# A change to a kernel

A Trainium2 kernel in Tile. Each change is traced through the code before it is run; then its result is given, and at the end why.

## The inputs

From the reference program:

~~~python
D_MODEL = 1024
BATCH = 1
SEQ = 1024
DEPTH = 1
CHUNK = 64
MIX_WIDTH = D_MODEL
RET_WIDTH = MIX_WIDTH // 2
RWKV_WIDTH = MIX_WIDTH - RET_WIDTH
RET_HEADS = 4
RET_HEAD_DIM = RET_WIDTH // RET_HEADS
RWKV_HEAD_DIM = 64
RWKV_HEADS = RWKV_WIDTH // RWKV_HEAD_DIM
DECAY_LORA = 64
AAA_LORA = 64
GATE_LORA = 128
RWKV_COLS = 3 * RWKV_WIDTH + DECAY_LORA + AAA_LORA + GATE_LORA
IN_COLS = 4 * RET_WIDTH + RWKV_COLS
N_GROUPS = 4
EXPERTS_PER_GROUP = 8
N_EXPERTS = N_GROUPS * EXPERTS_PER_GROUP
TOP_K = 2
D_EXPERT = 512
MOE_BLOCK = 128
ROPE_BASE = 10000.0
NORM_EPS = 1e-6
RET_GN_EPS = 1e-5
RWKV_GN_EPS = 64e-5
MLA_HEADS = 8
MLA_Q_LORA = 256
MLA_KV_LORA = 128
MLA_NOPE_DIM = 64
MLA_ROPE_DIM = 32
MLA_V_DIM = 64
ROPE_THETA = 10000.0
Q_BLOCK = 128
SC_DIM = 256
SC_WIDTH = 3
SSD_HEADS = 4
SSD_HEAD_DIM = 64
SSD_GROUPS = 2
SSD_STATE = 128
SSD_CONV_WIDTH = 4
SSD_CHUNK = 128
FFN_DIM = 2816
FFN_CONV_WIDTH = 3
MLA_QK_DIM = MLA_NOPE_DIM + MLA_ROPE_DIM
D_IN = sum(IN_WIDTHS)
def setup_inputs(seed=0):
    out = dict(first_inputs(seed))
    for name, value in second_inputs(seed + 1).items():
        if name != "x":
            out[name + "_2"] = value
    return out
def setup_inputs(seed=0):
    import zlib
    import numpy as np
    out = dict(_drawn_inputs(seed))
    spreads = {}
    factors = {'rwkv_k_k': 2.984,
     'b_route_group': 3.036,
     'norm_mix_post_2': 3.482,
     'norm_ffn_pre_2': 3.415,
     'norm_ffn_post_2': 17.771,
     'mla_q_norm_2': 8.0,
     'mla_kv_norm_2': 8.0,
     'ssd_conv_b_2': 3.513,
     'ssd_d_2': 49.375,
     'ssd_norm_2': 23.698,
     'ffn_conv_b_2': 3.478}
    for name, (base, spread) in spreads.items():
        noise = np.random.default_rng([zlib.crc32(name.encode()), seed]).standard_normal(out[name].shape)
        drawn = base * np.exp(spread * noise) if base else spread * noise
        out[name] = __import__('jax').numpy.asarray(drawn.astype(out[name].dtype))
    for name, factor in factors.items():
        out[name] = (out[name] * factor).astype(out[name].dtype)
    return out
~~~

## The kernel

This version passes the check below. Parts that the changes do not touch are left out, as marked.

~~~python
import math
from contextlib import ExitStack
import numpy as np
import concourse.bacc as bacc
import concourse.bass as bass
import concourse.tile as tile
from concourse import mybir
from concourse.bass_utils import run_bass_kernel_spmd
from concourse.masks import make_identity
F32 = mybir.dt.float32
F32R = mybir.dt.float32r
BF = mybir.dt.bfloat16
I32 = mybir.dt.int32
AF = mybir.ActivationFunctionType
OP = mybir.AluOpType
AX = mybir.AxisListType
PSUM = bass.MemoryType.PSUM
P = 128
D = 1024
S = 1024
NT = S // P
# ... lines 22 to 24 left out
    K.nc.gpsimd.tensor_tensor(out, x, K.mhalf.to_broadcast(list(x.shape)), op=OP.pow)
# ... lines 26 to 29 left out
class Scope:
    def __init__(self, tc, side="left"):
        self.tc, self.side, self.ctx = tc, side, ExitStack()
    def __call__(self, name, bufs=1, space=None):
        kw = dict(space=space) if space is not None else dict(side=self.side)
        return self.ctx.enter_context(self.tc.tile_pool(name=name, bufs=bufs, **kw))
    def close(self):
        self.ctx.close()
class Stream:
    def __init__(self, pool, items, depth, name, dt=F32):
        self.pool, self.items, self.depth, self.name, self.dt = pool, items, depth, name, dt
        self.tiles, self.n = [], 0
    def ahead(self, n):
        while len(self.tiles) < min(n, len(self.items)):
            shape, fill = self.items[len(self.tiles)]
            t = self.pool.tile(shape, self.dt, name=self.name, bufs=self.depth)
            fill(t)
            self.tiles.append(t)
    def get(self):
        self.ahead(self.n + self.depth)
        t = self.tiles[self.n]
        self.n += 1
        return t
    def take(self, n):
        self.ahead(self.n + n)
        self.n += n
        return self.tiles[self.n - n:self.n]
class Ring:
# ... lines 58 to 62 left out
    def tile(self, shape, dt, name, bufs):
        p, n = self.slots[self.n % bufs]
        self.n += 1
        return p.tile(shape, dt, name=name, bufs=n)
    def tiles(self, kinds, dt, bufs):
# ... lines 68 to 70 left out
def host1(i):
# ... lines 72 to 77 left out
    cols = lambda v: np.asarray(v).reshape(-1, P).T
# ... lines 79 to 101 left out
        same = m // 64 == c // 64
# ... lines 103 to 122 left out
def host2(i):
# ... lines 124 to 141 left out
    cols = lambda v: np.asarray(v).reshape(-1, P).T
# ... lines 143 to 146 left out
    o["pos"] = np.ascontiguousarray(f["positions"].reshape(NT, P).T)
    o["invf"] = np.broadcast_to((np.float32(1.0) / np.float32(10000.0) ** (
        np.arange(0, 32, 2, dtype=np.float32) / np.float32(32)))[None], (P, 16)).astype(np.float32)
    o["ssd_row"] = np.concatenate([f["ssd_dt_bias"], f["ssd_a_log"], f["ssd_d"]], axis=1)
    o["mix_post"], o["ffn_post"] = f["norm_mix_post"], f["norm_ffn_post"]
    o["w2_out"] = f["w_out"][0]
    o["ffn_up"] = np.ascontiguousarray(f["ffn_w_up"][0].reshape(8, P, 2 * FB, P).transpose(2, 1, 0, 3)).reshape(2 * FB, P, 1024)
    o["ffn_down"] = f["ffn_w_down"][0]
    return o
HD, C = 64, 64
NB, NJ = 2, 2
NC = NB * NJ
E05 = math.exp(-0.5)
RET_EPS, RWKV_EPS, EPS = 1e-5, 64e-5, 1e-6
PC = {"g1": 0, "mu": 8, "w0": 22, "a0": 26, "kk": 30, "ka": 34, "rk": 38}
NPC = 42
def row_scale(K, pool, sums, n, eps, name, engine=None):
    m = pool.tile(list(sums.shape), F32, name=name + "_m")
    (engine or K.nc.vector).tensor_scalar(m, sums, 1.0 / n, eps, op0=OP.mult, op1=OP.add)
    r = pool.tile(list(sums.shape), F32, name=name + "_r")
    rsqrt(K, r, m)
    return r
def split_in(nc, pool, raw, bufs, name="w"):
    hi = pool.tile(list(raw.shape), F32R, name=name + "hi", bufs=bufs)
    lo = raw.bitcast(F32R)
    nc.scalar.activation(hi, raw, AF.Copy)
    nc.vector.tensor_sub(lo, raw, hi.bitcast(F32))
    return hi, lo
def split_w(nc, pool, raw, bufs, name="w"):
    hi = pool.tile(list(raw.shape), F32R, name=name + "hi", bufs=bufs)
    lo = pool.tile(list(raw.shape), F32R, name=name + "lo", bufs=bufs)
    nc.scalar.activation(hi, raw, AF.Copy)
    nc.vector.tensor_sub(lo, raw, hi.bitcast(F32))
    return hi, lo
def row_sums(nc, pool, rows, name="ss", junk="junk", bufs=1):
    ss = pool.tile([P, len(rows)], F32, name=name)
    for i, x in enumerate(rows):
        nc.scalar.activation(pool.tile([P, D], F32, name=junk, bufs=bufs), x, AF.Square, accum_out=ss[:, i:i + 1])
    return ss
def normed_T(nc, tc, K, load, gains, xhi, xlo, pool, ps, G=2, between=lambda q: None, scales=None, xbufs=4,
             names=("junk", "xn"), behind=None, halves=False):
    V = nc.vector
    scales = scales or (lambda rows: row_scale(K, pool, row_sums(nc, pool, rows, junk=names[0], bufs=xbufs if names[0] == names[1] else 1), D, EPS, "nr"))
    for q in range(NT // G):
        with ExitStack() as ctx:
            if q and behind:
                ctx.enter_context(tc.issue_after(behind[-1].ins))
            rows = load(range(G * q, G * q + G))
        with ExitStack() as ctx:
            if halves and 2 * q == NT // G:
                ctx.enter_context(tc.issue_after(part.ins))
            r = scales(rows)
        xn = []
        for i in range(G):
            y = pool.tile([P, D], F32, name=names[1], bufs=xbufs)
            if i % 2 and q > halves:
                nc.scalar.activation(y, rows[i], AF.Copy, scale=r[:, i:i + 1])
            else:
                V.tensor_scalar(y, rows[i], r[:, i:i + 1], None, op0=OP.mult)
            xn.append(y)
        between(q)
        s = slice(q * G * P, (q + 1) * G * P)
        for k0 in range(0, 8, 4 // G):
            p = ps.tile([P, 4 // G, G * P], F32, name="tr")
            for j in range(4 // G):
                k = k0 + j
                for i in range(G):
                    nc.tensor.transpose(p[:, j, i * 128:(i + 1) * 128], xn[i][:, k * 128:(k + 1) * 128], K.ident)
            for j in range(4 // G):
                k = k0 + j
# ... lines 217 to 232 stand in the diff
        if t:
            then(t - 1)
    then(t)
PRI = 200
class Halves:
    def __init__(self, pool):
        self.bank, self.n = pool.tile([P, 2, 256], F32, name="halves"), 0
    def tile(self, shape, dt, name):
        self.n += 1
        t = self.bank[:, self.n % 2, 0:math.prod(shape[1:])]
        ax = "abc"[:len(shape) - 1]
        return t.rearrange("p (%s) -> p %s" % (" ".join(ax), " ".join(ax)), **dict(zip(ax, shape[1:])))
def mixers1(tc, K, a, mixd, after):
    nc = tc.nc
    V, A, G = nc.vector, nc.scalar, nc.gpsimd
    s_c, s_x, s_w = Scope(tc), Scope(tc), Scope(tc, "right")
    posted = []
    cp = s_c("m1c")
    pc = cp.tile([P, NPC], F32, name="pc")
    nc.sync.dma_start(pc, a["pc"])
    xp = s_w("m1x")
    xhi = xp.tile([P, 8, S], F32R, name="xhi")
    xlo = xp.tile([P, 8, S], F32R, name="xlo")
    ww = s_w("m1w", 2)
    op_ = s_w("m1o", 2)
    pj = s_x("m1pj", 2, PSUM)
    def group_rows(g):
        return [i + NB * g + b for i in (4, 8, 0) for b in range(NB)]
    first = [(12, 0)] + [(b, 0) for b in group_rows(0)]
    later = [[(13, 0), (12, 1)] + [(b, 1) for b in group_rows(0)] + [(13, 1)]]
    for g in range(1, 4 // NB):
        later.append([(b, hf) for hf in range(2) for b in group_rows(g)])
    items = []
    for b, _ in first + sum(later, []):
        items.append(([P, 1024], lambda t, b=b: nc.sync.dma_start(t, a["w_rwkv"][b])))
    for h in range(4):
        for i in range(4):
            items.append(([P, 1024], lambda t, h=h, i=i: nc.sync.dma_start(t, a["w_ret"][h, :, i * 1024:(i + 1) * 1024])))
    ws = Stream(ww, items, 2, "w1")
    with tc.tile_pool(name="m1n", bufs=2) as np_, tc.tile_pool(name="m1p", bufs=2, space=PSUM) as ps:
        def load(t):
            x = np_.tile([P, D], F32, name="x", bufs=8)
            nc.sync.dma_start(x, a["x"][t * P:(t + 1) * P])
            return x
        normed_T(nc, tc, K, lambda ts: [load(t) for t in ts], pc[:, 0:8], xhi, xlo, np_, ps, between=lambda q: ws.ahead(2), halves=True)
    def col(name, i):
        return pc[:, PC[name] + i:PC[name] + i + 1]
    def const(name, shape, src):
        t = cp.tile(shape, F32, name=name)
        nc.sync.dma_start(t, a[src])
        return t
    gnb = const("gnb", [P, 4, HD], "rwkv_gn")
    par = const("par", [P, 2], "parity")
    dc = cp.tile([P, 14 + 16], F32, name="dc")
    mu0 = PC["mu"]
    V.tensor_scalar(dc[:, 0:14], pc[:, mu0:mu0 + 14], -1.0, 1.0, op0=OP.mult, op1=OP.add)
    V.tensor_scalar(dc[:, 14:22], pc[:, PC["w0"]:PC["w0"] + 8], 0.5, None, op0=OP.mult)
    V.tensor_scalar(dc[:, 26:30], pc[:, PC["ka"]:PC["ka"] + 4], 0.5, None, op0=OP.mult)
    V.tensor_scalar(dc[:, 22:26], dc[:, 26:30], -1.0, 1.0, op0=OP.mult, op1=OP.add)
    hones = cp.tile([P, 2], F32, name="hones")
    G.memset(hones, 0.0)
    G.memset(hones[0:64, 0:1], 1.0)
    G.memset(hones[64:128, 1:2], 1.0)
    reset = cp.tile([P, NC, C], F32, name="reset")
    G.memset(reset, 1.0)
    G.memset(reset[:, :, 0:1], 0.0)
    gmask = cp.tile([P, 2, C], F32, name="gmask")
# ... lines 300 to 316 left out
    def rows_of(b, hf):
# ... lines 318 to 320 left out
        for k in range(8):
            mm3(nc, p, hi[:, k * 128:(k + 1) * 128], lo[:, k * 128:(k + 1) * 128],
                xhi[:, k, s], xlo[:, k, s], k == 0, k == 7)
        o = op_.tile([P, 512], F32, name="rkv")
        A.activation(o, p, AF.Copy, scale=dc[:, b:b + 1])
# ... lines 326 to 330 left out
        if b == 12:
            A.activation(o[0:64], o[0:64], AF.Tanh)
        if b == 13:
            A.activation(o, o, AF.Tanh, scale=0.5)
# ... lines 335 to 353 left out
    def retention(h):
        w = [split_w(nc, ww, ws.get(), 4) for _ in range(4)]
# ... lines 356 to 361 left out
        for t in range(NT):
# ... lines 363 to 369 left out
            for k in range(8):
                hi, lo = w[k // 2]
                cs = slice((k % 2) * 512, (k % 2 + 1) * 512)
                mm3(nc, p, xhi[:, k, ts_], xlo[:, k, ts_], hi[:, cs], lo[:, cs], k == 0, k == 7)
# ... lines 374 to 379 left out
            A.activation(vh, p[:, 256:384], AF.Copy, scale=rd[:, 4 + h:5 + h])
            th = rp.tile([P, P], F32, name="th", bufs=1)
            A.activation(th, p[:, 384:512], AF.Tanh, scale=0.5)
# ... lines 383 to 387 left out
            for j in range(2):
                nc.tensor.transpose(pt[:, j, :], rq[:, j].rearrange("p b d -> p (b d)"), K.ident)
            qkT = rp.tile([P, 2, P], F32, name="qkT")
            A.activation(qkT, pt, AF.Copy)
            pa = rps.tile([P, P], F32, name="rps")
            nc.tensor.matmul(pa, qkT[:, 1, :], qkT[:, 0, :], start=True, stop=True)
            am = rp.tile([P, P], F32, name="am", bufs=1)
            V.tensor_mul(am, pa, rm)
            po = rps.tile([P, 2, P], F32, name="rps")
            nc.tensor.matmul(po[:, 0], am, vh, start=True, stop=(t == 0))
            if t:
                nc.tensor.matmul(po[:, 0], qkT[:, 0, :], Sp, start=False, stop=True)
            if t < NT - 1:
                nc.tensor.matmul(po[:, 1], rq[:, 1].rearrange("p b d -> p (b d)"), vh, start=True, stop=True)
            A.activation(yh[:, i, :], po[:, 0], AF.Copy, scale=rd[:, h:h + 1])
            if t < NT - 1:
                Sn = rp.tile([P, P], F32, name="Sr")
                if t:
                    V.scalar_tensor_tensor(Sn, Sp, g128, po[:, 1], op0=OP.mult, op1=OP.add)
                else:
                    V.tensor_copy(Sn, po[:, 1])
                Sp = Sn
            st = rp.tile([P, 6], F32, name="st6")
            V.bn_stats(st, yh[:, i, :])
            V.bn_aggr(mv[:, i, :], st)
            if i == NH - 1:
                m = rp.tile([P, NH], F32, name="rvm")
                V.tensor_scalar(m, mv[:, :, 1], RET_EPS, 4.0, op0=OP.add, op1=OP.mult)
                rs = rp.tile([P, NH], F32, name="rvr")
                rsqrt(K, rs, m)
                G.tensor_tensor(gh, gh, rg[:, None, :].to_broadcast([P, NH, P]), op=OP.mult)
                for j in range(NH):
                    V.tensor_scalar(yh[:, j, :], yh[:, j, :], mv[:, j, 0:1], rs[:, j:j + 1], op0=OP.subtract, op1=OP.mult)
                G.tensor_tensor(yh, yh, gh, op=OP.mult)
                p = rps.tile([P, NH, P], F32, name="rps")
                for j in range(NH):
                    nc.tensor.transpose(p[:, j], yh[:, j], K.ident)
                A.activation(yh, p, AF.Copy)
                G.dma_start(mixd[h, :, (t + 1 - NH) * P:(t + 1) * P], yh.rearrange("p t c -> p (t c)"))
            yield
    lp = s_x("m1l", 3)
    tp = s_x("m1t", 1)
    pg = s_x("m1pg", 2, PSUM)
    pi = Halves(s_x("m1pi", 1, PSUM))
    pch = s_x("m1pc", 1, PSUM)
    W, T = NC * C, NJ * C
    TC = cp.tile([P, 16, 32], F32, name="TC")
    Xd = cp.tile([P, 16, 32], F32, name="Xd")
    G.memset(TC, 0.0)
    def factors(g, q, lup):
        T5 = lambda name, bufs=1: tp.tile([P, NB, T], F32, name=name, bufs=bufs)
        ts_ = slice(q * T, (q + 1) * T)
        c4 = lambda x: x.rearrange("p b (j t) -> p (b j) t", j=NJ)
        flat = lambda x: x.rearrange("p b t -> p (b t)")
        v, r, k = tp.tile([P, NC, 2, C], F32, name="v"), T5("r"), T5("k")
        wa = tp.tile([P, T], F32, name="wa")
        for b, x in ((8, v), (0, r), (4, k)):
            b += NB * g
            if x is v:
                nc.sync.dma_start(v.rearrange("p (b j) x t -> p b (j x t)", j=NJ),
                                  vd[b - 8:b - 8 + NB, :, 2 * q * T:2 * (q + 1) * T].rearrange("b p t -> p b t"))
            else:
                nc.sync.dma_start(x, rkvd[b:b + NB, :, ts_].rearrange("b p t -> p b t"))
        nc.sync.dma_start(wa, rkvd[12, :, ts_])
        UV = lp.tile([P, NC, 2, C], F32, name="UV")
        vt = lp.tile([P, NC, C], F32, name="vt")
        p = pg.tile([P, NC, 128], F32, name="pg")
        for c in range(NC):
            nc.tensor.transpose(p[:, c, :], v[:, c].rearrange("p x t -> p (x t)"), K.ident)
        A.activation(UV[64:128, :, 0, :], p[64:128, :, 0:64], AF.Copy)
        A.activation(UV[0:64, :, 1, :], p[0:64, :, 64:128], AF.Copy)
# ... lines 459 to 472 stand in the diff
        G.memset(eL[:, :, 0:1], 1.0)
        A.activation(eL[:, :, 1:C + 1], c4(L), AF.Exp)
        A.activation(L, L, AF.Exp, scale=-1.0)
        d = T5("d")
        for b in range(NB):
            A.activation(d[:, b], k[:, b], AF.Square, scale=col("kk", NB * g + b))
        p = pg.tile([P, NB, 2], F32, name="pg")
        for b in range(NB):
            nc.tensor.matmul(p[:, b, :], d[:, b], hones, start=True, stop=True)
        ssm = tp.tile([P, NB, 2], F32, name="ssm")
        V.tensor_scalar(ssm, p, 1e-24, None, op0=OP.max)
        rinv = tp.tile([P, NB, 2], F32, name="rinv")
        rsqrt(K, rinv, ssm)
        rb = T5("d")
        A.activation(rb.rearrange("p b (h d) -> p (b h) d", d=64),
                     rinv.rearrange("p b h -> p (b h)")[:, :, None].to_broadcast([P, 2 * NB, 64]), AF.Copy)
        p = pg.tile([P, NB, T], F32, name="pg")
        for b in range(NB):
            nc.tensor.transpose(p[:, b], rb[:, b], K.ident)
        kp, kk = T5("kp"), T5("kk")
        for b in range(NB):
            hp = NB * g + b
            A.activation(kp[:, b], tha[:, b], AF.Identity, scale=dc[:, 26 + hp:27 + hp], bias=dc[:, 22 + hp:23 + hp])
            V.scalar_tensor_tensor(kk[:, b], k[:, b], col("kk", hp), p[:, b], op0=OP.mult, op1=OP.mult)
        G.tensor_tensor(kp, kp, k, op=OP.mult)
        AR = lp.tile([P, NC, 2, C], F32, name="AR")
        V.scalar_tensor_tensor(AR[:, :, 0, :], c4(kk), -1.0, eL[:, :, 0:C], op0=OP.mult, op1=OP.mult)
        G.tensor_tensor(AR[:, :, 1, :], c4(r), eL[:, :, 1:C + 1], op=OP.mult)
        for b in range(NB):
            V.scalar_tensor_tensor(r[:, b], r[:, b], col("rk", NB * g + b), kp[:, b], op0=OP.mult, op1=OP.mult)
        p = pg.tile([P, NC], F32, name="pg")
        for c in range(NC):
            for h in range(2):
                nc.tensor.matmul(p[hs[h], c:c + 1], c4(r)[hs[h], c], K.ones_col[hs[h]], start=True, stop=True)
        bon = lp.tile([P, NC], F32, name="bon")
        V.tensor_copy(bon, p)
        V.scalar_tensor_tensor(kk, tha, 1.0, kk, op0=OP.add, op1=OP.mult)
        BK = tp.tile([P, NC, 2, C], F32, name="BK")
        for h in range(2):
            V.scalar_tensor_tensor(BK[hs[h], :, h, :], c4(kk)[hs[h]], 0.5, c4(L)[hs[h]], op0=OP.mult, op1=OP.mult)
            G.tensor_tensor(BK[hs[h], :, 1 - h, :], c4(kp)[hs[h]], c4(L)[hs[h]], op=OP.mult)
        dC = lp.tile([P, NB, NJ], F32, name="dC")
        G.tensor_copy(dC.rearrange("p b j -> p (b j)"), eL[:, :, C])
        GR = lp.tile([P, NC, 2, 2, C], F32, name="GR")
        ps2 = [pg.tile([P, NC, 128], F32, name="pg") for _ in range(2)]
        for c in range(NC):
            for h in range(2):
                nc.tensor.matmul(ps2[h][:, c, :], BK[hs[h], c], AR[hs[h], c], start=True, stop=True)
        for h in range(2):
            V.tensor_tensor(GR[:, :, h].rearrange("p c r t -> p c (r t)"), ps2[h],
                            gmask.rearrange("p r t -> p (r t)")[:, None, :].to_broadcast([P, NC, 128]), op=OP.mult)
        p = pg.tile([P, NC, C], F32, name="pg")
        for c in range(NC):
            for h in range(2):
                o = hs[1 - h]
                nc.tensor.matmul(p[hs[h], c, :], GR[o, c, h, 0, :], UV[o, c, h, :], start=True, stop=True)
        gv = lp.tile([P, NC, C], F32, name="gv", bufs=2)
        A.activation(gv, p, AF.Copy)
        BKt = lp.tile([P, NC, 128], F32, name="BKt", bufs=2)
        p = pg.tile([P, NC, 128], F32, name="pg")
        for c in range(NC):
            nc.tensor.transpose(p[:, c, :], BK[:, c], K.ident)
        A.activation(BKt, p, AF.Copy)
        return dict(AR=AR, GR=GR, dC=dC, BKt=BKt, UV=UV, vt=vt, bon=bon, gv=gv)
    Q = [slice(32 * q, 32 * q + 32) for q in range(4)]
    hs = [slice(64 * h, 64 * h + 64) for h in range(2)]
    def inverse(f):
# ... lines 540 to 602 left out
    def chain(f, XT, S0):
# ... lines 604 to 615 left out
        for j in range(NJ):
            zs = gv[:, j]
            if not none or j:
                for b in range(NB):
                    A.activation(Sd[:, j, b], St[j][:, b], AF.Copy, scale=f["dC"][:, b, j:j + 1])
                z = pch.tile([P, NB, C], F32, name="ch")
                for b in range(NB):
                    for h in range(2):
                        nc.tensor.matmul(z[hs[h], b], f["AR"][hs[h], b * NJ + j, 0, :], St[j][hs[h], b, :],
# ... lines 625 to 627 left out
            for b in range(NB):
                for h in range(2):
                    nc.tensor.matmul(u[hs[h], b], XT[hs[h], b * NJ + j, :], gv[hs[h], j, b], start=True, stop=True)
            V.tensor_copy(UV[hs[0], j, :, 0], u[hs[0]])
            A.activation(UV[hs[1], j, :, 1], u[hs[1]], AF.Copy)
            s = pch.tile([P, NB, C], F32, name="ch")
            for b in range(NB):
                for h in range(2):
                    c = b * NJ + j
                    nc.tensor.matmul(s[hs[h], b], f["BKt"][:, c, 64 * h:64 * h + 64], f["UV"][:, c, h, :],
# ... lines 638 to 645 left out
    def post(g, q, f, lup, St):
        ts_ = slice(q * T, (q + 1) * T)
        sg = tp.tile([P, T], F32, name="sg")
        nc.sync.dma_start(sg, rkvd[13, :, ts_])
        yp = pg.tile([P, NC, C], F32, name="pg")
        for c in range(NC):
            b, j = divmod(c, NJ)
            for h in range(2):
                nc.tensor.matmul(yp[hs[h], c, :], f["AR"][hs[h], c, 1, :], St[j][hs[h], b, :], start=(c == 0), stop=False,
                                 skip_group_check=True)
        for c in range(NC):
            for h in range(2):
                nc.tensor.matmul(yp[hs[h], c, :], f["GR"][:, c, h, 1, :], f["UV"][:, c, h, :], start=False, stop=(c == NC - 1),
                                 skip_group_check=True)
        m = lp.tile([P, NC], F32, name="ym")
        V.tensor_reduce(m, yp, axis=AX.X, op=OP.add)
# ... lines 662 to 667 left out
        V.tensor_reduce(vr, sq, axis=AX.X, op=OP.add)
# ... lines 669 to 676 left out
        for b in range(NB):
            for h in range(2):
                for j in range(NJ):
                    nc.tensor.matmul(gp[hs[j], b, h], lup[:, b, 256 + 64 * h:320 + 64 * h], sg[:, j * C:(j + 1) * C],
# ... lines 681 to 684 left out
        for b in range(NB):
            nc.tensor.transpose(p[:, b].rearrange("p h t -> p (h t)"),
                                y[:, b * NJ:(b + 1) * NJ].rearrange("p j d -> p (j d)"), K.ident)
        V.tensor_mul(gt, p, gt)
        b = 4 + NB * g
        for j in range(NJ):
            t0 = q * T + j * C
            nc.sync.dma_start(mixd[b:b + NB, :, t0:t0 + C].rearrange("b (h d) t -> d b h t", h=2), gt[hs[j]])
    NQ, NG = S // T, 4 // NB
    NS = NG * NQ
    lups, fs = {}, {}
    def dense():
        for g, todo in enumerate(later):
            for n, (b, hf) in enumerate(todo):
# ... lines 699 to 701 left out
        for h in range(4):
            for _ in retention(h):
                yield NS
        s_w.close()
        for _ in after(pj, posted):
            yield NS
    def stage1(s):
        g, q = divmod(s, NQ)
        if q == 0:
            lup = lp.tile([P, NB, 384], F32, name="lup", bufs=2)
            for b in range(NB):
                hp = NB * g + b
                nc.sync.dma_start(lup[:, b, 0:256], a["lora_up"][hp])
                nc.sync.dma_start(lup[:, b, 256:384], a["g_up"][:, hp * 128:(hp + 1) * 128])
            lups[g] = lup
# ... lines 717 to 741 left out
    for _ in work:
# ... lines 743 to 747 left out
class Out1:
    def __init__(self, tc, K, a, mixd):
        self.tc, self.K, self.a, self.mixd = tc, K, a, mixd
# ... lines 751 to 765 left out
    def product(self, t, pp, name):
# ... lines 767 to 774 left out
        hi, lo = self.mp.tiles([([P, 8, P], "mhi"), ([P, 8, P], "mlo")], F32R, len(self.mp.slots))
# ... lines 776 to 789 left out
    def rest(self, xnd, xd, lg, wst):
        tc, nc, K, a = self.tc, self.tc.nc, self.K, self.a
        V, A, G = nc.vector, nc.scalar, nc.gpsimd
        self.wst = wst
        with ExitStack() as ctx:
# ... lines 795 to 812 left out
            def route(t):
                h = self.h[t]
                xT = rp.tile([P, 8, P], F32, name="xT")
                for q in range(2):
                    p = tr.tile([P, 4, P], F32, name="tr")
                    for i in range(4):
                        k = 4 * q + i
                        nc.tensor.transpose(p[:, i, :], h[:, k * P:(k + 1) * P], K.ident)
# ... lines 821 to 834 left out
            for t in range(OUT_EARLY, NT):
                for _ in self.product(t, pp, "po"):
# ... lines 837 to 861 left out
    st.engine = nc.sync
# ... lines 863 to 871 left out
def moe(tc, K, a, xn, lg, w12, yd, wst, s_m, then):
# ... lines 873 to 876 left out
    rt = ctx.enter_context(tc.tile_pool(name="rt", bufs=1, side="right"))
    rps = ctx.enter_context(tc.tile_pool(name="rps", bufs=2, space=PSUM))
    V = nc.vector
# ... lines 880 to 886 left out
        V.tensor_reduce(mx, src, axis=AX.X, op=OP.max)
# ... lines 888 to 891 left out
        V.tensor_reduce(m, e, axis=AX.X, op=OP.max)
# ... lines 893 to 907 left out
    for k, oh in enumerate((oh1, oh2)):
# ... lines 909 to 911 left out
    C = tl([NT, NE], "C", BF)
# ... lines 913 to 948 left out
        V.tensor_scalar(f, pt, 0.0, 8192.0, op0=OP.is_equal, op1=OP.mult)
        V.scalar_tensor_tensor(out_s, pt, -1.0, f, op0=OP.add, op1=OP.add)
        return V.tensor_scalar(out_g, out_s, 1, None, op0=OP.logical_shift_right)
# ... lines 952 to 958 left out
        V.tensor_reduce(gs, ge, axis=AX.X, op=OP.add)
# ... lines 960 to 962 left out
        V.tensor_scalar(wsum, e2, 1.0, None, op0=OP.add)
# ... lines 964 to 967 left out
    V.tensor_reduce(mx, cnt, axis=AX.X, op=OP.max)
    over_i = K.keep.tile([P, 1], I32, name="over_i")
    V.tensor_scalar(over_i, mx, float(SLOTS), None, op0=OP.is_gt)
# ... lines 971 to 974 left out
    ps = xctx.enter_context(tc.tile_pool(name="mps", bufs=2, space=PSUM))
    chain, chained = [], [False]
    class Expert:
# ... lines 978 to 991 left out
        def split(self, w, c):
# ... lines 993 to 996 left out
            hi, lo = (t[:, 0:n] for t in spl.tiles([([P, 1024], "mhi"), ([P, 1024], "mlo")], F32R, len(spl.slots)))
# ... lines 998 to 1004 left out
        def xT(self):
            hi, lo = self.x = [act.tile([P, 7, SLOTS], F32R, name="x" + n) for n in ("hi", "lo")]
            for q in range(2):
                p = ps.tile([P, 4, SLOTS], F32, name="mtr")
                for k in range(4):
                    nc.tensor.transpose(p[:, k, :], self.xg[:, 4 * q + k::8], K.ident[:SLOTS, :SLOTS])
# ... lines 1011 to 1018 left out
        def product(self, w, c):
            if w == "g" and c == 0:
                self.o = {"g": ps.tile([SLOTS, 512], F32, name="pg"), "u": ps.tile([SLOTS, 512], F32, name="pu")}
            o, (xhi, xlo) = self.o[w], self.x
            hi, lo = self.split(w, c)
            for j in range(2):
# ... lines 1025 to 1028 left out
                mm3(nc, o, xhi[:, k, :], xlo[:, k, :], hi[:, j * 512:(j + 1) * 512],
# ... lines 1030 to 1035 left out
        def hT(self):
            p = ps.tile([P, 4, SLOTS], F32, name="mtr")
            for k in range(4):
                nc.tensor.transpose(p[:, k, :], self.h[:, k::4], K.ident[:SLOTS, :SLOTS])
            hhi, hlo = self.hs = [act.tile([P, 7, SLOTS], F32R, name="x" + n)[:, 0:4] if self.last else
# ... lines 1041 to 1044 left out
        def down(self, k):
            if k == 0:
                if self.last:
                    self.y = [ps.tile([SLOTS, 512], F32, name=n) for n in ("pg", "pu")]
                else:
                    py = ps.tile([SLOTS, 1024], F32, name="py", bufs=1)
                    self.py, self.y = py, [py[:, c * 512:(c + 1) * 512] for c in range(2)]
            hi, lo = self.split("d", k)
            for c in range(2):
                mm3(nc, self.y[c], self.hs[0][:, k, :], self.hs[1][:, k, :],
# ... lines 1055 to 1087 left out
    wst.engine = nc.gpsimd
    with tc.issue_after(g.ins):
        wst.ahead(AHEAD + 2)
    wst.engine = nc.sync
    E[0].xT()
    E[0].whole()
    for e, x in enumerate(E):
# ... lines 1095 to 1126 left out
    for i, s in enumerate(scat):
# ... lines 1128 to 1131 left out
    then()
    over = nc.values_load(over_i[0:1, 0:1], min_val=0, max_val=1)
    with tc.If(over > 0):
# ... lines 1135 to 1138 left out
        ps = ctx.enter_context(tc.tile_pool(name="ops", bufs=1, space=PSUM))
        so = act.tile([P, NE, MORE], I32, name="so")
        go = act.tile([P, NE, MORE], I32, name="go")
        for b in range(1, MORE + 1):
            slot_table(b, act, ps, so[:, :, b - 1], go[:, :, b - 1])
# ... lines 1144 to 1150 left out
        V.tensor_reduce(nbs, nbf, axis=AX.X, op=OP.add)
# ... lines 1152 to 1171 left out
def pi_parts(n, bits=8):
    out, rest = [], TWO_PI
    for _ in range(n - 1):
# ... lines 1175 to 1179 left out
def rope_table(nc, K, a, pool, ps, c0, c1, t):
    V, A = nc.vector, nc.scalar
# ... lines 1182 to 1187 left out
    T = lambda name: pool.tile([P, NT, 16], F32, name=name)
    ang, n, r, c = T("ang"), T("rn"), T("rr"), T("rc")
    V.tensor_tensor(ang, pf[:, :, None].to_broadcast([P, NT, 16]), inv[:, None, :].to_broadcast([P, NT, 16]), op=OP.mult)
    V.tensor_scalar(n, ang, 1.0 / TWO_PI, None, op0=OP.mult)
    V.tensor_scalar(n, n, 12582912.0, None, op0=OP.add)
    V.tensor_scalar(n, n, 12582912.0, None, op0=OP.subtract)
# ... lines 1194 to 1208 left out
    for q in range(2):
        p = ps.tile([P, 512], F32, name="tr")
        for i in range(4):
            nc.tensor.transpose(p[:, i * P:(i + 1) * P], t[:, 4 * q + i, :], K.ident)
# ... lines 1213 to 1215 left out
    V = nc.vector
# ... lines 1217 to 1219 left out
    V.tensor_scalar(s, e, 2.0, None, op0=OP.add)
# ... lines 1221 to 1228 left out
    V.tensor_scalar(e, x, 0.0, None, op0=OP.max)
    V.scalar_tensor_tensor(out, q, 2.0, e, op0=OP.mult, op1=OP.add)
ROWS = 4
def first_loads(tc, a, xd, pc):
# ... lines 1233 to 1238 left out
    s_r = Scope(tc, "right")
    raw = s_r("m2fr")
    ws = []
    for k in range(8):
        w, g = raw.tile([P, 452], F32, name="wt%d" % k), pc[:, k:k + 1]
        nc.sync.dma_start(w, a["w2_tm"][:, k * 452:(k + 1) * 452])
        hi, lo = hl[k]
        nc.scalar.activation(hi, w, AF.Copy, scale=g)
        nc.vector.scalar_tensor_tensor(lo, w, g, hi.bitcast(F32), op0=OP.mult, op1=OP.subtract)
        ws.append((hi, lo))
    s_r.close()
    tc.nc.sync.dma_start(fg, a["final_gain"].to_broadcast([P, D]))
    for t in range(ROWS):
        tc.nc.sync.dma_start(h[t], xd[t * P:(t + 1) * P])
    return ws, fg, h, s
def block2(tc, K, a, w12, yd, xd, out, wt, fg, h, s_f):
    nc = tc.nc
    V, A, G = nc.vector, nc.scalar, nc.gpsimd
    s_c = Scope(tc)
    cp = s_c("m2c")
    pc = K.pc2
    srow = cp.tile([P, 3, 4], F32, name="srow")
    half = cp.tile([P, 30], F32, name="half")
    V.tensor_scalar(half, pc[:, QC["cw"]:QC["cw"] + 30], 0.5, None, op0=OP.mult)
    s_q, s_x, s_t = Scope(tc), Scope(tc), Scope(tc)
    qp = s_q("m2q")
    cs = qp.tile([P, 2, S], F32, name="cs")
    G.memset(cs[0:64, 0], 1.0)
    G.memset(cs[64:128, 1], 1.0)
    yss = qp.tile([P, NT], F32, name="yss")
    xp = s_x("m2x")
    xhi = xp.tile([P, 8, S], F32R, name="xhi")
    xlo = xp.tile([P, 8, S], F32R, name="xlo")
    wraw = s_x("m2wr")
    ws = Stream(wraw, [([P, 1024], lambda t, b=b: nc.sync.dma_start(t, a["w2_cm"][b])) for b in range(14)], 2, "wc")
    wspl = Ring(wraw, 1)
    pk = s_x("m2pk", 3, PSUM)
    pj = s_t("m2pj", 3, PSUM)
    up = s_t("m2ut")
    tm0 = up.tile([P, NT, 452], F32, name="tm0")
    ssq = up.tile([P, NT, 2], F32, name="ssq")
    w0 = wt
    ss1 = cp.tile([P, NT], F32, name="ss1")
    with tc.tile_pool(name="m2n", bufs=2) as np_, tc.tile_pool(name="m2np", bufs=2, space=PSUM) as ps:
        def rows(t):
            y = [np_.tile([P, D], F32, name="y%d" % k, bufs=4) for k in range(2)]
            src = yd[t * 256:(t + 1) * 256].rearrange("(p k) d -> p k d", k=2)
            for k in range(2):
                nc.sync.dma_start(y[k], src[:, k])
            if t < ROWS:
                x = h[t]
            else:
                x = np_.tile([P, D], F32, name="h", bufs=NT - ROWS)
                nc.sync.dma_start(x, xd[t * P:(t + 1) * P])
            for k in range(2):
                with ExitStack() as held:
                    if t == 1 and k:
                        held.enter_context(tc.issue_after(K.scaled.ins))
                    V.scalar_tensor_tensor(x, y[k], w12[:, t, k:k + 1], x, op0=OP.mult, op1=OP.add)
            junk = lambda: np_.tile([P, D], F32, name="junk", bufs=1)
            A.activation(junk(), x, AF.Square, accum_out=ss1[:, t:t + 1])
            u = x if t else y[0]
            V.tensor_tensor(u, x, fg, op=OP.mult)
            ss2 = np_.tile([P, 1], F32, name="ss2")
            A.activation(junk(), u, AF.Square, accum_out=ss2)
            G.dma_start(xd[t * P:(t + 1) * P], u)
            m = np_.tile([P, 1], F32, name="m12")
            V.tensor_scalar(m, ss1[:, t:t + 1], EPS / D, EPS * EPS, op0=OP.mult, op1=OP.add)
# ... lines 1307 to 1313 stand in the diff
            for k in range(8):
                mm3(nc, p, xhi[:, k, ts_], xlo[:, k, ts_], *w0[k], k == 0, k == 7)
            A.activation(tm0[:, t], p, AF.Copy)
            A.activation(p[:, 0:256], tm0[:, t, 0:256], AF.Square, accum_out=ssq[:, t, 0:1])
# ... lines 1318 to 1324 stand in the diff
    s_v = Scope(tc, "right")
    y_cs = s_v("m2v").tile([P, 4, S], F32, name="y_cs")
    y_cv, y_sd = y_cs[:, 0:2], y_cs[:, 2:4]
    ty = s_v("m2y").tile([P, 4 * S], F32, name="tm_y")
    tm = ty[:, 0:NT * 452].rearrange("p (t c) -> p t c", c=452)
    y_at = ty.rearrange("p (k s) -> p k s", k=4)
    s_s = Scope(tc, "right")
    zz = y_sd
    sp = s_s("m2s")
    s_w = Scope(tc, "right")
    xbc = [sp.tile([P, S], F32, name="xbc%d" % i) for i in range(6)]
    V.tensor_scalar(ssq[:, :, 0], ssq[:, :, 0], 0.5, None, op0=OP.mult)
    rl = row_scale(K, up, ssq, 128, EPS, "rl")
    V.tensor_copy(tm[:, :, 384:452], tm0[:, :, 384:452])
    for t in range(NT):
        V.tensor_scalar(tm[:, t, 0:256], tm0[:, t, 0:256], rl[:, t, 0:1], None, op0=OP.mult)
        V.tensor_scalar(tm[:, t, 256:384], tm0[:, t, 256:384], rl[:, t, 1:2], None, op0=OP.mult)
    s_t.close()
    wspl.add(s_w("m2ws"), 1)
    up = s_x("m2u", 2)
    pj = pk
    def block():
        w = ws.get()
        wk = w.rearrange("p (k c) -> p k c", k=8)
        G.tensor_tensor(wk, wk, pc[:, 0:8, None].to_broadcast([P, 8, P]), op=OP.mult)
        hi, lo = wspl.tiles([([P, 1024], "wchi"), ([P, 1024], "wclo")], F32R, 2)
        A.activation(hi, w, AF.Copy)
        V.tensor_sub(lo, w, hi.bitcast(F32))
        for hf in range(2):
            p = pj.tile([P, 512], F32, name="pj")
            for k in range(8):
                mm3(nc, p, hi[:, k * P:(k + 1) * P], lo[:, k * P:(k + 1) * P],
                    xhi[:, k, hf * 512:(hf + 1) * 512], xlo[:, k, hf * 512:(hf + 1) * 512], k == 0, k == 7)
            yield p
    ones = sp.tile([P, P], F32, name="ones")
    V.memset(ones, 1.0)
    tri = sp.tile([P, P], F32, name="tri")
    G.affine_select(tri, ones, pattern=[[1, P]], compare_op=OP.is_ge, fill=0.0, base=0, channel_multiplier=-1)
    aft = sp.tile([P, P], F32, name="aft")
    G.affine_select(aft, ones, pattern=[[-1, P]], compare_op=OP.is_gt, fill=0.0, base=0, channel_multiplier=1)
    dt = sp.tile([P, NT, 4], F32, name="dt")
    adt = sp.tile([P, NT, 4], F32, name="adt")
    ae = sp.tile([P, 4], F32, name="ae")
    dec = sp.tile([P, 3, NT, 4], F32, name="dec")
    def decays(ps):
        V.tensor_tensor(adt, tm[:, :, 448:452], srow[:, 0:1, :].to_broadcast([P, NT, 4]), op=OP.add)
        softplus(nc, xbc[4][:, 0:16 * NT].rearrange("p (i t h) -> p i t h", i=4, t=NT), dt, adt)
        A.activation(ae, srow[:, 1, :], AF.Exp)
        V.scalar_tensor_tensor(adt, dt, -1.0, ae[:, None, :].to_broadcast([P, NT, 4]), op0=OP.mult, op1=OP.mult)
        p = ps.tile([P, 512], F32, name="tr")[:, 0:12 * NT].rearrange("p (i c) -> p i c", i=3)
        for i, m in enumerate((tri, aft, ones)):
            nc.tensor.matmul(p[:, i, :], m, adt.rearrange("p t h -> p (t h)"), start=True, stop=True)
        A.activation(dec.rearrange("p i t h -> p i (t h)"), p, AF.Exp)
    def padded():
        u = up.tile([P, S + 4], F32, name="cu")
        G.memset(u[:, 0:4], 0.0)
        return u
    for j in range(6):
        u = padded()
        for hf, p in enumerate(block()):
            A.activation(u[:, 4 + hf * 512:4 + (hf + 1) * 512], p, AF.Copy)
        b = (j + 2) % 6
        tap = lambda i: half[:, 6 * i + b:6 * i + b + 1]
        y = up.tile([P, S], F32, name="cy")
        A.activation(y, u[:, 4:], AF.Identity, scale=tap(3), bias=half[:, 24 + b:25 + b])
        for i in (2, 1, 0):
            V.scalar_tensor_tensor(y, u[:, 1 + i:1 + i + S], tap(i), y, op0=OP.mult, op1=OP.add)
        th = up.tile([P, S], F32, name="cth", bufs=1)
        A.activation(th, y, AF.Tanh)
        V.scalar_tensor_tensor(xbc[j], th, 1.0, y, op0=OP.add, op1=OP.mult)
        if j == 1:
            with tc.tile_pool(name="m2rt", bufs=1) as rt, tc.tile_pool(name="m2rp", bufs=2, space=PSUM) as ps:
                rope_table(nc, K, a, rt, ps, cs[:, 0], cs[:, 1], xbc[5])
                decays(ps)
    def others():
        for j in range(2):
            for hf, p in enumerate(block()):
                A.activation(zz[:, j, hf * 512:(hf + 1) * 512], p, AF.Copy)
                yield
        for j in range(2):
            tap = lambda i: pc[:, QC["sc"] + 2 * i + j:QC["sc"] + 2 * i + j + 1]
            c = up.tile([P, S], F32, name="cth", bufs=1)
            for hf, p in enumerate(block()):
# ... lines 1408 to 1410 left out
            for hf, p in enumerate(block()):
# ... lines 1412 to 1414 left out
            A.activation(y, u[:, 4:], AF.Copy, scale=tap(2))
            for i in (1, 0):
                V.scalar_tensor_tensor(y, u[:, 2 + i:2 + i + S], tap(i), y, op0=OP.mult, op1=OP.add)
            for hf, p in enumerate(block()):
# ... lines 1419 to 1429 left out
    def ssd(c):
        s = slice(c * P, (c + 1) * P)
        p = pt.tile([P, 2, P], F32, name="tr")
        for i in range(2):
            nc.tensor.transpose(p[:, i, :], xbc[4 + i][:, s], K.ident)
# ... lines 1435 to 1449 left out
        for g in range(2):
            nc.tensor.matmul(pb[:, g, :], xbc[g][:, s], xbc[2 + g][:, s], start=True, stop=True)
            nc.tensor.transpose(pb[:, 2 + g, :], xbc[g][:, s], K.ident)
# ... lines 1453 to 1458 left out
        py = pu.tile([P, 2, 256], F32, name="pu")
# ... lines 1460 to 1482 left out
    def gated(c, y):
        z = zz[:, :, c * P:(c + 1) * P]
        zr = pt.tile([P, 2, P], F32, name="tr")
        for i in range(2):
            nc.tensor.transpose(zr[:, i], z[:, i], K.ident)
        zt = sd.tile([P, 2, P], F32, name="zt")
        A.activation(zt, zr, AF.Tanh, scale=0.5)
        V.scalar_tensor_tensor(zt, zt, 1.0, zr, op0=OP.add, op1=OP.mult)
        V.tensor_mul(z, y, zt)
        A.activation(zt, z, AF.Square, accum_out=yss[:, c:c + 1])
    work = others()
    ys = []
    for c in range(NT):
        ys.append(ssd(c))
        for _ in range(UNITS[c]):
# ... lines 1498 to 1502 left out
    for _ in work:
# ... lines 1504 to 1522 left out
    for i in range(4):
        for j in range(2, 4):
            V.tensor_copy(sel[32 * j:32 * j + 32, 32 * i:32 * i + 32], K.ident[32 * j:32 * j + 32, 32 * j:32 * j + 32])
# ... lines 1526 to 1533 left out
    def latents(i):
        c = (0, 128, 256, 320)[i]
        for q in range(2):
            p = pt.tile([P, 512], F32, name="tr")
            for t in range(4):
                nc.tensor.transpose(p[:, t * P:(t + 1) * P], tm[:, 4 * q + t, c:c + 128], K.ident)
            s = slice(q * 512, (q + 1) * 512)
            if i < 3:
                g = gains[:, i:i + 1]
                A.activation(lhi[i][:, s], p, AF.Copy, scale=g)
# ... lines 1544 to 1546 left out
    def rope_keys(hf):
# ... lines 1548 to 1550 left out
        for x, r in enumerate((slice(64, 128), slice(0, 64))):
# ... lines 1552 to 1554 left out
    def rope_copy(hf):
        s = slice(hf * 512, (hf + 1) * 512)
        for x, r in enumerate((slice(64, 128), slice(0, 64))):
            G.tensor_copy(kq[1][r, 2 * x:2 * x + 2, s], kq[0][r, 2 * x:2 * x + 2, s])
    def up_k(i, hf, pu):
# ... lines 1560 to 1563 left out
        for x, r in enumerate((slice(0, 64), slice(64, 128))):
# ... lines 1565 to 1583 left out
    def ssd_out(i, q, pu):
        p = pu.tile([P, 512], F32, name="pu")
        for t in range(4):
            nc.tensor.transpose(p[:, t * P:(t + 1) * P], zz[:, i, (4 * q + t) * P:(4 * q + t + 1) * P], K.ident)
        A.activation(y_sd[:, i, q * 512:(q + 1) * 512], p, AF.Copy, scale=pc[:, QC["sn"] + i:QC["sn"] + i + 1])
# ... lines 1589 to 1603 left out
    V.tensor_scalar(ysr, ysr, 0.5, None, op0=OP.mult)
# ... lines 1605 to 1614 left out
    V.tensor_copy(eye, K.ident)
# ... lines 1616 to 1621 left out
    def scores(qb, hd):
# ... lines 1623 to 1625 left out
        p = pS.tile([P, S], F32, name="S")
# ... lines 1627 to 1634 left out
        A.activation(pr[:, 0:n], p[:, 0:n], AF.Exp, bias=mx, accum_out=sm)
# ... lines 1636 to 1638 left out
    def values(n, qb, i):
# ... lines 1640 to 1642 left out
        for c in range(0, qb + 1, 4):
            m = min(4, qb + 1 - c)
            ts = []
            for x, pr in enumerate(prs):
                p = pT.tile([P, 4, P], F32, name="T")
                for j in range(m):
                    nc.tensor.transpose(p[:, j], pr[:, (c + j) * P:(c + j + 1) * P], K.ident)
# ... lines 1650 to 1655 left out
            for j in range(m):
                k = c + j
                for x, hd in enumerate(hds):
# ... lines 1659 to 1674 left out
    for n, (qb, i) in enumerate(jobs):
# ... lines 1676 to 1715 left out
    def post(parts, gain, x, pool):
        m = pool.tile([P, D], F32, name="mix")
        ss = pool.tile([P, 2], F32, name="mss")
        for c, p in enumerate(parts):
# ... lines 1720 to 1724 left out
        V.scalar_tensor_tensor(x, m, r, x, op0=OP.mult, op1=OP.add)
        return m
    def mixed(t):
# ... lines 1728 to 1730 left out
        A.activation(x2, x2, AF.Copy, scale=r1[:, t:t + 1])
# ... lines 1732 to 1749 left out
        A.activation(m, x2, AF.Square, accum_out=ss)
        r = row_scale(K, rp, ss, D, EPS, "xr")
        A.activation(m, x2, AF.Copy, scale=r)
# ... lines 1753 to 1755 left out
    def weights(b):
        def parts(x):
            hi, lo = wp.tiles([([P, 512], "wfhi"), ([P, 512], "wflo")], F32R, len(wp.slots))
# ... lines 1759 to 1777 left out
    class Pair:
# ... lines 1779 to 1781 left out
        def product(self, p, x, first):
            hi, lo = next(self.w)
            xh, xl = X[x]
            for k in range(4):
                s = slice(k * P, (k + 1) * P)
                for i, (l, r) in enumerate(((hi[:, s], xl), (lo[:, s], xh), (hi[:, s], xh))):
# ... lines 1788 to 1825 left out
        def conv(self, i):
# ... lines 1827 to 1829 left out
            A.activation(y, c, AF.Identity, scale=tap(2), bias=pc[:, QC["fb"] + b:QC["fb"] + b + 1])
# ... lines 1831 to 1841 left out
    for t in range(NT):
# ... lines 1843 to 1848 left out
        for q in range(2):
            p = pn.tile([P, 4, P], F32, name="tr")
            for j in range(4):
                k = 4 * q + j
                nc.tensor.transpose(p[:, j], x[:, k * P:(k + 1) * P], K.ident)
# ... lines 1854 to 1897 left out
    hp = s_h("fh")
# ... lines 1899 to 1914 left out
    W = lambda k, c: lambda t: nc.sync.dma_start(t, wd[k][:, c])
    T = lambda k, i: lambda t: nc.sync.dma_start(t, td[k][:, i])
# ... lines 1917 to 1919 left out
    bl = [W(k, 0) for k in ks] + [W(k + HB, 0) for k in ks] + [T(k, i) for i in (T2, T3, T1, T4) for k in ks] + [W(k + HB, 1) for k in ks]
    hring, bring, wdp = Ring(s_h("fhr"), 2), Ring(s_h("fbr"), 2), Ring(s_h("fdw"), 1)
    hs = Stream(hring, [([P, 512], f) for f in hl], 8, "hr")
# ... lines 1923 to 1929 left out
    def both(x, w):
        hh, hl, wh, wl = wdp.tiles([([P, 512], n) for n in ("hh", "hl", "wdhi", "wdlo")], F32R, KL + 1)
# ... lines 1932 to 1935 left out
    for b in range(FB):
# ... lines 1937 to 1943 left out
        if b == FB - 1:
            part0 = both(hs.take(1)[0], bs.take(1)[0])
# ... lines 1946 to 1951 left out
        if b == HB + 1:
            hs.ahead(2)
# ... lines 1954 to 1966 left out
    bankA, bankB = ([q.tile([P, 512], F32, name=n) for q, n in z for _ in range(2)] for z in (((px, "px"), (pj, "pe")), ((pj, "pa"), (pd, "pd"))))
# ... lines 1968 to 1970 left out
    def down(bank, first, value, then=None):
# ... lines 1972 to 1974 left out
        def products(k, i, h, w):
            s = slice(i * P, (i + 1) * P)
            for n, (l, r) in enumerate(((h[0], w[1]), (h[1], w[0]), (h[0], w[0]))):
                nc.tensor.matmul(bank[i], l[:, s], r, start=first and k == 0 and n == 0, stop=k == HB - 1 and n == 2, skip_group_check=True)
        n = HB - KL if then else HB
# ... lines 1980 to 1984 left out
        for i in range(4) if then else ():
            for k, (h, w) in zip(range(n, HB), last):
                products(k, i, h, w)
            then(i)
    def plain1(k):
        G.dma_start(S1[k], hd[k][:, 512:])
        return load(hs)[0] if k else None
    def plain2(k):
        a12, a11 = load(hs, 2)
        V.tensor_sub(S3[k], a11, S1[k])
        return a12
    def second(k):
        V.tensor_sub(S2[k], load(hs)[0], S3[k])
        return S2[k]
    def diff(k):
        V.tensor_add(S1[k], S1[k], load(hs)[0])
        return S3[k]
    def rest(k):
        x = load(hs)[0]
        V.tensor_sub(x, x, S2[k])
        return x
    def rows(t):
        x = rp.tile([P, D], F32, name="fx", bufs=5)
        nc.sync.dma_start(x, xd[t * P:(t + 1) * P])
        return x, [None, None], rp.tile([P, 2], F32, name="mss", bufs=5)
# ... lines 2010 to 2012 left out
        A.activation(rp.tile([P, 512], F32, name="mjunk", bufs=2), p, AF.Square, accum_out=ss[:, c:c + 1])
# ... lines 2014 to 2037 left out
    down(bankB, False, lambda k: load(hs)[0])
    for i in range(4):
        V.tensor_add(o21[:, i], o21[:, i], bankB[i])
    for i in range(4):
        st = rows(4 + i)
# ... lines 2043 to 2045 left out
    sts = [rows(i) for i in range(4)]
    for i, st in enumerate(sts):
# ... lines 2048 to 2057 left out
def build(nc, a, out):
    with tile.TileContext(nc, schedule_with_timeline_sim=True) as tc, tc.tile_pool(name="cst", bufs=1) as cst, \
            tc.tile_pool(name="dr", bufs=1, space=bass.MemoryType.DRAM) as dr:
        K = Consts()
        K.cst, K.nc = cst, nc
        K.mhalf = cst.tile([P, 1], F32, name="mhalf")
        nc.gpsimd.memset(K.mhalf, -0.5)
        K.log_g = log_g()
        K.ident = cst.tile([P, P], F32, name="ident")
        make_identity(nc, K.ident)
        K.pc2 = cst.tile([P, NQC], F32, name="pc2")
        nc.sync.dma_start(K.pc2, a["pc2"])
        K.ones_col = cst.tile([P, 1], F32, name="ones_col")
        nc.vector.memset(K.ones_col, 1.0)
        K.ones_bf = cst.tile([P, P], BF, name="ones_bf")
        nc.vector.memset(K.ones_bf, 1.0)
        K.before_bf = cst.tile([P, P], BF, name="before_bf")
        nc.gpsimd.affine_select(K.before_bf, K.ones_bf, pattern=[[1, P]], compare_op=OP.is_gt, fill=0.0, base=0,
                                channel_multiplier=-1)
        K.blk256 = cst.tile([P, NT], F32, name="blk256")
        nc.gpsimd.iota(K.blk256, pattern=[[256, NT]], base=0, channel_multiplier=0,
                       allow_small_or_imprecise_dtypes=True)
# ... lines 2080 to 2082 left out
        K.dr = dr
# ... lines 2084 to 2088 left out
        K.keep = s_k("keep")
# ... lines 2090 to 2107 left out
~~~

## The check

Each version is built for the chip and then run in the instruction-level simulator with its race detector on. The run must end, and the outputs must be finite and agree with the reference within bounds. A version can fail by a data race, a semaphore race, a deadlock, NaN or inf, wrong values, a read of memory that it has not written, or a refusal by the build. The simulator fills memory that was never written with NaN and refuses most reads of bytes that still belong to an earlier tile. Tile gives a tile its slot at its first write; tiles of one tag take their slots in the order in which the code first writes them, while other ready work may be reordered; a deadlock over slots is found when the kernel is built.

## Change 1, to the kernel above

~~~diff
--- before.py
+++ after.py
@@ -217,16 +217,14 @@
                 hi, lo = xhi[:, k, s], xlo[:, k, s]
                 part = nc.scalar.activation(hi, p[:, j], AF.Copy, scale=gains[:, k:k + 1])
                 V.scalar_tensor_tensor(lo, p[:, j], gains[:, k:k + 1], hi.bitcast(F32), op0=OP.mult, op1=OP.subtract)
-def scaled_T(nc, K, tiles, xhi, xlo, pool, ps, then=lambda t: None):
-    for t, (x, r) in enumerate(tiles):
+def parts_T(nc, K, tiles, xhi, xlo, ps, then=lambda t: None):
+    for t, x in enumerate(tiles):
         s = slice(t * P, (t + 1) * P)
-        dg = pool.tile([P, P], F32, name="diag")
-        K.scaled = nc.vector.tensor_scalar(dg, K.ident, r, None, op0=OP.mult)
         for q in range(2):
             p = ps.tile([P, 4, P], F32, name="tr")
             for j in range(4):
                 k = 4 * q + j
-                nc.tensor.matmul(p[:, j], x[:, k * P:(k + 1) * P], dg, start=True, stop=True)
+                nc.tensor.transpose(p[:, j], x[:, k * P:(k + 1) * P], K.ident)
             hi, lo = xhi[:, 4 * q:4 * q + 4, s], xlo[:, 4 * q:4 * q + 4, s]
             nc.scalar.activation(hi, p, AF.Copy)
             nc.vector.tensor_sub(lo, p, hi.bitcast(F32))
@@ -459,14 +457,14 @@
         A.activation(vt[0:64], p[0:64, :, 0:64], AF.Copy)
         A.activation(vt[64:128], p[64:128, :, 64:128], AF.Copy)
         L, tha = T5("L"), T5("tha")
-        p = pg.tile([P, 2, NB, T], F32, name="pg")
-        for i in range(2):
-            for b in range(NB):
-                nc.tensor.matmul(p[:, i, b], lup[:, b, i * 128:(i + 1) * 128], wa, start=True, stop=True)
+        wap = [pg.tile([P, NB, T], F32, name="pg") for _ in range(2)]
+        for b in range(NB):
+            for i in range(2):
+                nc.tensor.matmul(wap[i][:, b], lup[hs[i], b, i * 128:(i + 1) * 128], wa[hs[i]], start=True, stop=True)
         for b in range(NB):
             hp = NB * g + b
-            A.activation(L[:, b], p[:, 0, b], AF.Tanh, scale=0.5, bias=dc[:, 14 + hp:15 + hp])
-            A.activation(tha[:, b], p[:, 1, b], AF.Tanh, scale=0.5, bias=dc[:, 18 + hp:19 + hp])
+            A.activation(L[:, b], wap[0][:, b], AF.Tanh, scale=0.5, bias=dc[:, 14 + hp:15 + hp])
+            A.activation(tha[:, b], wap[1][:, b], AF.Tanh, scale=0.5, bias=dc[:, 18 + hp:19 + hp])
         V.tensor_scalar(L, L, -0.5 * E05, -0.5 * E05, op0=OP.mult, op1=OP.add)
         V.tensor_tensor_scan(flat(L), reset.rearrange("p c t -> p (c t)"), flat(L), 0.0, op0=OP.mult, op1=OP.add)
         eL = tp.tile([P, NC, C + 1], F32, name="eL")
@@ -1307,7 +1305,8 @@
             V.scalar_tensor_tensor(m, ss2, 1.0 / D, m, op0=OP.mult, op1=OP.add)
             r = np_.tile([P, 1], F32, name="r12")
             rsqrt(K, r, m)
-            return u, r
+            K.scaled = V.tensor_scalar(y[1], u, r, None, op0=OP.mult)
+            return y[1]
         def by_token(t):
             ts_ = slice(t * P, (t + 1) * P)
             p = pj.tile([P, 452], F32, name="pj")
@@ -1318,7 +1317,7 @@
             A.activation(p[:, 256:384], tm0[:, t, 256:384], AF.Square, accum_out=ssq[:, t, 1:2])
             if t == 2:
                 ws.ahead(2)
-        scaled_T(nc, K, (rows(t) for t in range(NT)), xhi, xlo, np_, ps, by_token)
+        parts_T(nc, K, (rows(t) for t in range(NT)), xhi, xlo, ps, by_token)
     nc.sync.dma_start(srow.rearrange("p a b -> p (a b)"), a["ssd_row"].to_broadcast([P, 12]))
     r1 = row_scale(K, cp, ss1, D, EPS, "fn")
     s_f.close()
~~~

### Trace

1. The hunks, in order.
- Hunk 1: `scaled_T` becomes `parts_T`. The `diag` tile and its VectorE write go, and with them that assignment of `K.scaled`. The matmul against `dg` becomes a transpose against `K.ident`, into the same `tr` tile [128, 4, 128].
- Hunk 2, in `factors`: one `pg` tile [128, 2, NB, T] becomes two, `wap[0]` and `wap[1]`, each [128, 2, 128]. The matmul operands shrink to `lup[hs[i], ...]` and `wa[hs[i]]`. The loop order becomes b outer, i inner. The Tanh reads move to `wap`.
- Hunk 3, in `rows`: a new VectorE write of `u * r` into `y[1]` (tag `y1`, bufs=4), which sets `K.scaled`; `rows` returns `y[1]`.
- Hunk 4: the call passes no pool.

2. Hunks 1 and 3, the values. The old matmul gave out[c, n] = sum over tokens m of x[m, c] * dg[m, n], with dg[m, n] = ident[m, n] * r[m]. That is x[n, c] * r[n]. The new code forms y1[n, c] = u[n, c] * r[n], and the transpose places it at [c, n]. Both give the same product. Shapes: `u` is [128, 1024] fp32, `r` is [128, 1] fp32, a pointer scalar, and each slice is [128, 128] into `p[:, j]`, 512 bytes per partition, four per 2 KiB bank. Output and input are both fp32, a 4-byte PSUM write. Nothing accumulates in `tr`, and the readers take all four slices after they are written.

3. Hunk 3, does the write clobber live data in `y[1]`? `y[1]` is filled by `nc.sync.dma_start(y[k], src[:, k])`. Its only earlier reader is `V.scalar_tensor_tensor(x, y[k], ...)` at k = 1, traced before the new write on the same tile, so Tile records the write-after-read. At t = 0, `u = y[0]`; at t = 1..7, `u = x`. `u` is never `y[1]`, so input and output do not overlap. `G.dma_start(xd[...], u)` still stores the unscaled `u`, which the new instruction only reads. The value in `xd` is unchanged.

4. Hunk 3, is `K.scaled` set before use? It is read at `if t == 1 and k`. The generator is lazy: `rows(0)` runs at the first trip of `enumerate(tiles)` and sets `K.scaled` at its end; `rows(1)` runs on the second trip. The edge thus runs from the k = 1 update of tile 1 to the scale of tile 0, both on VectorE. Could it form a cycle? The scale of tile 0 needs `u` of tile 0 and `r`, which comes from `ss1[:, 0:1]`, `ss2`, `m` and the GpSimd `pow`. None of these needs tile 1. The `junk` tag (bufs=1) is written in code order, tile 0's two Squares before tile 1's. The edge points backwards in trace order only.

5. Hunk 3, slots. `y1` now lives until the eight transposes of its trip finish. With four slots, t = 0..3 take slots at once; t = 4 waits for the release of `y1` of t = 0, t = 7 for that of t = 3. The transposes of trip t need `tr` (bufs=2), freed by the `hi` and `lo` reads of earlier halves. They also sit among `by_token(t - 1)` matmuls, which need `pj` and slices of earlier trips. No such dependency reaches a load of trip t + 4. A `y1` load that waits for its slot has the `x` load of its own trip behind it in code order only, and trip t does not need that load. `r12` (bufs=2) is now freed by the new scale rather than the `diag` write. SBUF shrinks by the two `diag` slots of 512 bytes.

6. Hunk 1, what goes with the removed block. The dependency of TensorE on `r` passed through `dg`; it now passes through `y[1]`. The wait of the `y0` and `h` releases on TensorE goes, since TensorE no longer reads `u`; the remaining readers are tracked accessors. `then(t)` after the loop still sees t = 7.

7. Hunk 2, the operands. `hs` is assigned after `def factors` in the enclosing function and is already used inside `factors`, which runs from `stage1` later. For i = 0: `lup[0:64, b, 0:128]` and `wa[0:64]`. For i = 1: `lup[64:128, b, 128:256]` and `wa[64:128]`. Both operands start on the same partition, 0 or 64, and the output starts at partition 0 with M = 128, N = 128. The Trainium skill, "TensorE: Matmul & The Clock Gate", requires the tile position to match the operands' start partitions at 0/32/64/96, which holds. Writers: `lup[:, b, 0:256]` by the DMA in `stage1`, `wa` by the DMA from `rkvd[12, :, ts_]`; the new reads are subsets of the old.

8. Hunk 2, are the dropped terms zero? The old product summed over all 128 rows. The printed line `A.activation(o[0:64], o[0:64], AF.Tanh)` for b == 12 shows rows 0..63 hold the decay input (DECAY_LORA = 64), leaving rows 64..127 for the other (AAA_LORA = 64). `L` takes i = 0 and rows 0..63; `tha` takes i = 1 and rows 64..127. The halves match their consumers. For the passing version to be right with a full contraction, the off blocks `lup[64:128, b, 0:128]` and `lup[0:64, b, 128:256]` must contribute nothing, since the decay term depends on the tanh half only. The lines of `host1` that build `lora_up` are left out.

9. Hunk 2, bank conflict between row tiles? The matmuls now alternate rows 0..63 and 64..127. The Trainium skill, "PSUM — Partial Sum Buffer", states that different row tiles cannot write one bank at the same time. The order is wap0[:,0], wap1[:,0], wap0[:,1], wap1[:,1]. Row tile 0 writes only `wap[0]` and row tile 64 only `wap[1]`. Each is its own tile, 1024 bytes padded to a bank, and both are live until the Tanh reads, so they hold different banks. Within one bank both writes come from one row tile. A reused slot waits for the release of the earlier tile, which follows its ScalarE or VectorE reader.

10. Hunk 2, flags. Every matmul has `start=True, stop=True`. The second into a bank clears the bits of columns 0..127 but keeps the data, and nothing adds there afterwards. Both slices are written before being read.

11. Hunk 2, `pg` slots (bufs=2). Sequence in `factors`: the `v` transpose tile, then `wap[0]`, `wap[1]`, then the `hones` tile. `wap[0]` is first written before `wap[1]`, as in code order. `wap[1]` needs the slot of the `v` tile, freed by four ScalarE copies that depend on the transposes and on slots for `UV` and `vt` (bufs=3). The `hones` tile needs `wap[0]` freed by two Tanh reads, which need only `dc`, `wap[0]` and `L`. `L` and `tha` (bufs=1) wait for readers of the previous `factors` call, whose `pg` tiles precede these in write order. `factors` returns no `pg` tile. The stage loop at lines 717 to 741 is left out. PSUM use stays at two banks for this tag.

12. Weighing. No fault follows from the printed lines. The riskiest new access is the pair of row-tiled matmuls, closed by `wap = [pg.tile([P, NB, T], F32, name="pg") for _ in range(2)]`, which gives each row tile its own bank. Next is the overwrite of `y[1]`, ordered by Tile after its single reader. Residual risk lies in the unprinted layout of `lora_up` and stage loop. The version is expected to pass.

Verdict before the run: it passes the check (chance of passing: 88 in 100).

### Result

The version passed the check. It also gave the right result on a Trainium2 chip.

## Why change 1 passed

A near version failed with a data race:

~~~text
PsumBankConflict: PSUM bank conflict (core 0): PE WRITE(pg_709) and the earlier PE WRITE(pg_709) both use PSUM bank 5, partitions 0-31, and nothing orders them: the earlier instruction is PE instruction #262 and engine PE is only synchronized with PE instructions through #208. PSUM collision: two Tensor Engine matmuls from different row tiles (stationary operands at SBUF partitions 0 and 64, tiling mode 64x128) write the same PSUM bank quadrant (partitions 0-127 and 0-127) without ordering. The PE array runs different row tiles of one tiling mode concurrently; on trn2 this is NRT error 1004 (PSUM_COLLISION) at 4 or more fp32 columns per matmul and silently wrong sums at 1-2 columns.
[cut]
~~~

From that version to this one:

~~~diff
--- before.py
+++ after.py
@@ -458,12 +458,12 @@
         A.activation(vt[64:128], p[64:128, :, 64:128], AF.Copy)
         L, tha = T5("L"), T5("tha")
-        p = pg.tile([P, 2, NB, T], F32, name="pg")
-        for i in range(2):
-            for b in range(NB):
-                nc.tensor.matmul(p[:, i, b], lup[hs[i], b, i * 128:(i + 1) * 128], wa[hs[i]], start=True, stop=True)
+        wap = [pg.tile([P, NB, T], F32, name="pg") for _ in range(2)]
+        for b in range(NB):
+            for i in range(2):
+                nc.tensor.matmul(wap[i][:, b], lup[hs[i], b, i * 128:(i + 1) * 128], wa[hs[i]], start=True, stop=True)
         for b in range(NB):
             hp = NB * g + b
-            A.activation(L[:, b], p[:, 0, b], AF.Tanh, scale=0.5, bias=dc[:, 14 + hp:15 + hp])
-            A.activation(tha[:, b], p[:, 1, b], AF.Tanh, scale=0.5, bias=dc[:, 18 + hp:19 + hp])
+            A.activation(L[:, b], wap[0][:, b], AF.Tanh, scale=0.5, bias=dc[:, 14 + hp:15 + hp])
+            A.activation(tha[:, b], wap[1][:, b], AF.Tanh, scale=0.5, bias=dc[:, 18 + hp:19 + hp])
         V.tensor_scalar(L, L, -0.5 * E05, -0.5 * E05, op0=OP.mult, op1=OP.add)
         V.tensor_tensor_scan(flat(L), reset.rearrange("p c t -> p (c t)"), flat(L), 0.0, op0=OP.mult, op1=OP.add)
~~~

The riskiest place is the pair of products in `factors`, whose operands shrink to `lup[hs[i], b, i * 128:(i + 1) * 128]` and `wa[hs[i]]`. With 64 rows each, starting at partitions 0 and 64, they become different row tiles, and both write output partitions 0-127.

The deciding rule comes from the Trainium skill, "PSUM — Partial Sum Buffer": different row tiles cannot write one bank at the same time, and software must keep them apart. The message agrees.

The line that holds it is `wap = [pg.tile([P, NB, T], F32, name="pg") for _ in range(2)]`. Each tile is 2 × 128 × 4 = 1024 bytes per partition, and both are live together, so each has its own bank, written by one row tile.

The near version kept `p = pg.tile([P, 2, NB, T], F32, name="pg")`, 2048 bytes, one bank. The message reports two PE writes of `pg_709` in bank 5, from stationary operands at partitions 0 and 64, both onto partitions 0-127 in tiling mode 64x128, which matches the i = 0 and i = 1 products. By the message, trn2 raises error 1004 at 4 or more columns, and these write 128; that version on a chip: not run. The kernel before the change used that same single tile, protected by `lup[:, b, ...]` and `wa` spanning all 128 rows, one full tile in program order.

The trace in hindsight. Step 9 decided it: it traced each row tile to its own `wap` tile and bank, which is the line the near version lacked.

Step 6 holds: before the change TensorE read `u`, which is `y[0]` at t = 0 and `x` at t = 1..7, and it now reads `y[1]` instead.

Step 8 rested on the left-out layout of `lora_up`; step 11 rested on the left-out stage loop; step 4 rested on the partly printed `rsqrt`. The correct outputs, in the simulator and on the chip, settle the dropped off blocks for these inputs, and the finished build settles the slot order.

To carry over. When a change cuts matmul operands from 128 rows to slices starting at different partitions, check that products from different row tiles of one tiling mode writing the same output partitions go to separate live PSUM tiles or are ordered by a wait or an explicit drain, not left unordered in slices of one bank-sized tile.
